# A change to a kernel

A Trainium2 kernel in raw Bass. Each change is traced through the code before it is run; then its result is given, and at the end why.

## The inputs

From the reference program:

~~~python
D_MODEL = 1024
BATCH = 1
SEQ = 2048
DEPTH = 1
CHUNK = 64
Q_BLOCK = 128
MIX_WIDTH = D_MODEL
DIFF_WIDTH = MIX_WIDTH // 2
HGRN_WIDTH = MIX_WIDTH - DIFF_WIDTH
DIFF_HEAD_DIM = 64
DIFF_HEADS = DIFF_WIDTH // (2 * DIFF_HEAD_DIM)
HGRN_EXPAND = 128
HGRN_HEADS = HGRN_WIDTH // HGRN_EXPAND
HGRN_DK = HGRN_EXPAND
HGRN_DV = HGRN_WIDTH // HGRN_HEADS
D_FF = ((8 * D_MODEL + 3 * 256 - 1) // (3 * 256)) * 256
NORM_EPS = 1e-6
IN_WIDTHS = (
    2 * DIFF_HEADS * DIFF_HEAD_DIM,
    2 * DIFF_HEADS * DIFF_HEAD_DIM,
    DIFF_HEADS * 2 * DIFF_HEAD_DIM,
    HGRN_HEADS * HGRN_DK,
    HGRN_HEADS * HGRN_DK,
    HGRN_HEADS * HGRN_DV,
    HGRN_HEADS * HGRN_DV,
)
D_IN = sum(IN_WIDTHS)
SPLIT_POINTS = tuple(int(v) for v in np.cumsum(IN_WIDTHS)[:-1])
kernel_name = "hymba_diffattn_hgrn2_trunk"
_drawn_inputs = setup_inputs
def setup_inputs(seed: int = 0) -> dict:
    key = jax.random.key(seed)
    ks = jax.random.split(key, 17)
    def normal(k, shape, scale):
        return jax.random.normal(k, shape, jnp.float32) * scale
    return {
        "x": normal(ks[0], (BATCH, SEQ, D_MODEL), 1.0),
        "attn_norm_g": 1.0 + normal(ks[1], (DEPTH, D_MODEL), 0.02),
        "w_in": normal(ks[2], (DEPTH, D_MODEL, D_IN), D_MODEL ** -0.5),
        "q_norm_g": 1.0 + normal(ks[3], (DEPTH, DIFF_HEAD_DIM), 0.02),
        "k_norm_g": 1.0 + normal(ks[4], (DEPTH, DIFF_HEAD_DIM), 0.02),
        "lambda_q1": normal(ks[5], (DEPTH, DIFF_HEAD_DIM), 0.1),
        "lambda_k1": normal(ks[6], (DEPTH, DIFF_HEAD_DIM), 0.1),
        "lambda_q2": normal(ks[7], (DEPTH, DIFF_HEAD_DIM), 0.1),
        "lambda_k2": normal(ks[8], (DEPTH, DIFF_HEAD_DIM), 0.1),
        "subln_g": 1.0 + normal(ks[9], (DEPTH, 2 * DIFF_HEAD_DIM), 0.02),
        "lower_bounds": normal(ks[10], (DEPTH, HGRN_HEADS * HGRN_DK), 0.1),
        "hgrn_norm_g": 1.0 + normal(ks[11], (DEPTH, HGRN_DV), 0.02),
        "w_out": normal(ks[12], (DEPTH, MIX_WIDTH, D_MODEL), MIX_WIDTH ** -0.5),
        "ffn_norm_g": 1.0 + normal(ks[13], (DEPTH, D_MODEL), 0.02),
        "w_gate": normal(ks[14], (DEPTH, D_MODEL, D_FF), D_MODEL ** -0.5),
        "w_up": normal(ks[15], (DEPTH, D_MODEL, D_FF), D_MODEL ** -0.5),
        "w_down": normal(ks[16], (DEPTH, D_FF, D_MODEL), D_FF ** -0.5),
    }
def setup_inputs(seed=0):
    import zlib
    import numpy as np
    out = dict(_drawn_inputs(seed))
    spreads = {}
    factors = {'q_norm_g': 4.432,
     'k_norm_g': 5.52,
     'lambda_q1': 8.0,
     'lambda_k2': 2.952,
     'subln_g': 4.934,
     'hgrn_norm_g': 6.869,
     'ffn_norm_g': 4.325}
    for name, (base, spread) in spreads.items():
        noise = np.random.default_rng([zlib.crc32(name.encode()), seed]).standard_normal(out[name].shape)
        drawn = base * np.exp(spread * noise) if base else spread * noise
        out[name] = __import__('jax').numpy.asarray(drawn.astype(out[name].dtype))
    for name, factor in factors.items():
        out[name] = (out[name] * factor).astype(out[name].dtype)
    return out
~~~

## The kernel

This version passes the check below. Parts that the changes do not touch are left out, as marked.

~~~python
import math
from contextlib import ExitStack
import concourse.bass as bass
from concourse import mybir
P = 128
D = 1024
SEQ = 2048
DH = 64
HEADS = 4
W = 512
D_FF = 2816
EPS = 1e-6
# ... lines 13 to 18 left out
KS = D // P
# ... lines 20 to 22 left out
FS = D_FF // P
OPERANDS = 7
# ... lines 25 to 32 left out
class Count:
    def __init__(self, sem, credit=0):
        self.sem, self.credit = sem, credit
    def wait(self, eng, value):
        eng.wait_ge(self.sem, value + self.credit)
# ... lines 38 to 49 left out
    def sb(self, name, shape, dt=F32):
        gap = -Alloc.used % LINE
        if gap and math.prod(shape[1:]) * 4 >= LINE:
            self.place(f"{name}_gap", [P, gap // 4], F32)
        return self.place(name, shape, dt)
    def bank(self, name):
        return self.ctx.enter_context(self.nc.psum_tensor(f"{self.prefix}_{name}", [P, 512], F32))
    def sem(self, name):
        return self.ctx.enter_context(self.nc.semaphore(f"{self.prefix}_{name}"))
# ... lines 59 to 79 left out
def make_level_masks(nc, pool, masks, work, made):
# ... lines 81 to 83 left out
    for m in range(masks.shape[1]):
# ... lines 85 to 88 left out
        view = work[:].rearrange("p (a n j) -> p a n j", a=chunks, j=j)
        for base, sign, end in ((0, 1, 0), (j - 1, -1, 1)):
            pool.wait_ge(made, steps + end + 1)
            nc.gpsimd.affine_select(out=view, in_=view, compare_op=ALU.is_ge, fill=0.0, base=base,
# ... lines 93 to 97 left out
def load_quadrants(sp, source, pair, dst, sem):
    view = source.rearrange("(s p) n -> p s n", p=P)
    for at, k, f in ((AT_A21, 0, 1), (AT_A22, 1, 1), (AT_A11, 0, 0), (AT_A12, 1, 0)):
        col = (2 * pair + f) * P
        sp.dma_start(dst[:, at], view[:, k * HALF_SLABS:(k + 1) * HALF_SLABS, col:col + P]).then_inc(sem, 16)
def sum_quadrants(nc, pool, f, made, done):
    nc.gpsimd.tensor_tensor(f[:, AT_S1], f[:, AT_A21], f[:, AT_A22], ALU.add).then_inc(made, 1)
    nc.gpsimd.tensor_tensor(f[:, AT_S3], f[:, AT_A11], f[:, AT_A21], ALU.subtract).then_inc(made, 1)
    pool.wait_ge(made, done + 1)
    nc.gpsimd.tensor_tensor(f[:, AT_S2], f[:, AT_S1], f[:, AT_A11], ALU.subtract).then_inc(made, 1)
    pool.wait_ge(made, done + 3)
    nc.gpsimd.tensor_tensor(f[:, AT_S4], f[:, AT_A12], f[:, AT_S2], ALU.subtract).then_inc(made, 1)
def store_ff_sums(sp, ff, q, ahead):
    half, q = divmod(q, FS)
    for at, src in zip((FF_S1, FF_S3, FF_S2, FF_S4), (ahead.ff_sum[:, 0, :], ahead.results[:, 1, :], ahead.ff_sum[:, 1, :], ahead.ff_sum[:, 2, :])):
        dst = ff[at][:, half * (SEQ // P // 4):(half + 1) * (SEQ // P // 4), q // 2, :]
        sp.dma_start(dst, src.rearrange("p (t n) -> p t n", n=P)).then_inc(ahead.ff_sums_stored, 16)
def sum_ff(nc, pool, ahead, done):
    a12, a21, a22, a11 = (ahead.results[:, n, :] for n in range(4))
    s1, s2, s4 = (ahead.ff_sum[:, n, :] for n in range(3))
    nc.gpsimd.tensor_tensor(s1, a21, a22, ALU.add).then_inc(ahead.ff_summed, 1)
    pool.wait_ge(ahead.ff_summed, done + 1)
    nc.gpsimd.tensor_tensor(a21, a11, a21, ALU.subtract).then_inc(ahead.ff_summed, 1)
    nc.gpsimd.tensor_tensor(s2, s1, a11, ALU.subtract).then_inc(ahead.ff_summed, 1)
    pool.wait_ge(ahead.ff_summed, done + 3)
    nc.gpsimd.tensor_tensor(s4, a12, s2, ALU.subtract).then_inc(ahead.ff_summed, 1)
def load_operand(sp, source, dst, sem):
    sp.dma_start(dst[:].bitcast(F32), source).then_inc(sem, 16)
class First:
    def __init__(self, a, landed, shared, lent):
        self.k_in, self.q_in, self.rf_in, self.rqk_in, self.small_in = landed
        self.shared, self.lent = shared, lent
        queries = lent[:, 1, :].rearrange("p (w m n) -> p w m n", w=2, m=2)
        self.q_hl, self.q_lh = queries[:, 0], queries[:, 1]
        self.v = lent[:, 0, :].bitcast(F32).rearrange("p (t n) -> p t n", n=P)
        self.k = a.sb("k", [P, 2, TB], F32R)
        self.rf = a.sb("rf", [P, HEADS, TB])
        self.lams = a.sb("lams", [P, 4, DH])
        self.g_col, self.rg_col = a.sb("g_col", [P, 1]), a.sb("rg_col", [P, 1])
# ... lines 137 to 146 stand in the diff
        self.ff_sum = a.sb("ff_sum", [P, 4, TB])
        last_full = self.full[:].rearrange("p (a b) s n -> p a (b s n)", a=2)
        self.w_raw = [t.rearrange("p (j n) -> p j n", j=2) for t in (shared[:, 0, :], shared[:, 1, :], last_full[:, 0], last_full[:, 1])]
        slabs = FS // 2
        operand = [lent[:, i, 0:slabs * P].rearrange("p (s n) -> p s n", n=P) for i in range(3)]
        self.f_raw, self.f_hi, self.f_lo = operand[0].bitcast(F32), operand[1], operand[2]
        self.w_hi, self.w_lo = (lent[:, i, slabs * P:slabs * P + 512] for i in (1, 2))
# ... lines 154 to 164 stand in the diff
def head_rows(scratch, h, base, tokens):
    return scratch[h * P + base:h * P + base + P, tokens].rearrange("(m p) n -> p m n", p=DH)
def load_queries(sp, mid, h, tokens, q_hl, q_lh, sem):
    for tile, names in ((q_hl, ("qk_hi", "qk_lo")), (q_lh, ("qk_lo", "qk_hi"))):
        for part, name in zip((slice(0, DH), slice(DH, P)), names):
            sp.dma_start(tile[part].bitcast(F32), head_rows(mid[name], h, 0, tokens)).then_inc(sem, 16)
def load_keys(sp, mid, h, tokens, dst, sem):
    for part, name in ((slice(0, DH), "qk_hi"), (slice(DH, P), "qk_lo")):
        sp.dma_start(dst[part].bitcast(F32), head_rows(mid[name], h, W, tokens)).then_inc(sem, 16)
def load_features(sp, scratch, b, dst, sem):
    sp.dma_start(dst, scratch[:, b * TB:(b + 1) * TB].rearrange("(h p) n -> p h n", p=P)).then_inc(sem, 16)
def project(nc, x, attn_g, w_in, q_g, k_g, ident, pair_sel, eps, out, masks, early, lambdas, subln_g, hgrn_g, w_out,
            out_operands):
    KH = KS // 2
    Q, K, V, HQ, HF, HI, HG = range(7)
    ORDER = (Q, K, HF, HQ, HG, HI, V)
    UNITS = 2 * len(ORDER)
    TOTAL = BLOCKS * UNITS
    GROUPS = BLOCKS * len(ORDER)
    SQUARE_UNIT, SCALE_UNIT = 4, 6
    FIRST_PIECE = 8
    SLABS = {8: (0, 1, 2), 10: (3, 4, 5), 12: (6, 7)}
    w_view = w_in.rearrange("(s p) n -> p s n", p=P)
# ... lines 188 to 191 left out
    with ExitStack() as ctx:
        a = Alloc(nc, ctx, "proj")
        x_tok = early.shared[:].rearrange("p a (b n) -> p (a b) n", n=D)
        junk = a.sb("junk", [P, D])
# ... lines 196 to 204 left out
        w_raw = [a.sb(f"w_raw{b}", [P, KH, W]) for b in range(2)]
        w_hi = [a.sb(f"w_hi{b}", [P, KH, W], F32R) for b in range(2)]
        w_lo = [a.sb(f"w_lo{b}", [P, KH, W], F32R) for b in range(2)]
# ... lines 208 to 227 left out
        w_in_sem = [a.sem(f"w_in{b}") for b in range(2)]
        w_hi_made = a.sem("w_hi_made")
        w_lo_made = a.sem("w_lo_made")
# ... lines 231 to 274 left out
        def _(sp):
            def load_x(nb, t):
                sp.dma_start(x_tok[:, t, :], x[nb * TB + t * P:nb * TB + (t + 1) * P, :]).then_inc(x_in[t], 16)
            def load_w(n):
                g, half = divmod(n % UNITS, 2)
                src = w_view[:, half * KH:(half + 1) * KH, ORDER[g] * W:(ORDER[g] + 1) * W]
                sp.dma_start(w_raw[n % 2][:], src).then_inc(w_in_sem[n % 2], 16)
# ... lines 282 to 287 left out
            def copy_out_operands():
                for at, k, d in ((AT_B11, 0, 0), (AT_B21, 1, 0), (AT_B22, 1, 1)):
                    rows, cols = slice(k * D // 2, (k + 1) * D // 2), slice(d * 512, (d + 1) * 512)
                    sp.dma_start(out_operands[at].rearrange("p (s n) -> p s n", n=512),
                                 w_out[rows, cols].rearrange("(s p) n -> p s n", p=P)).then_inc(copied, 16)
# ... lines 293 to 323 left out
            load_w(0)
            load_x(0, 2)
            load_x(0, 3)
            load_w(1)
# ... lines 328 to 331 left out
            for n in range(TOTAL):
                b, u = divmod(n, UNITS)
                if n + 2 < TOTAL:
                    sp.wait_ge(w_lo_made, n + 1)
                    load_w(n + 2)
# ... lines 337 to 360 left out
        def _(pool):
            make_level_masks(nc, pool, masks, mask_work, mask_step)
            pool.wait_ge(mask_step, 4 * masks.shape[1])
            for i in range(HALF_SLABS):
                pool.wait_ge(piece_in, 16 * (i + 1))
                nc.gpsimd.tensor_tensor(mask_work[:], b22, b12, ALU.subtract).then_inc(piece_made, 1)
                pool.wait_ge(piece_made, 4 * i + 1)
                nc.gpsimd.tensor_tensor(b12, b12, b11, ALU.subtract).then_inc(piece_made, 1)
                pool.wait_ge(piece_made, 4 * i + 2)
                nc.gpsimd.tensor_tensor(b22, b22, b12, ALU.subtract).then_inc(piece_made, 1)
                pool.wait_ge(piece_made, 4 * i + 3)
                nc.gpsimd.tensor_tensor(b21, b22, b21, ALU.subtract).then_inc(piece_made, 1)
        @block.scalar
        def _(act):
            def split_w(n):
# ... lines 376 to 380 left out
                nc.scalar.activation(w_hi[n % 2][:], w_raw[n % 2][:], ACT.Copy).then_inc(w_hi_made, 1)
# ... lines 382 to 388 left out
            def root_x(nb, tiles):
                act.wait_ge(squares_made, nb * SUB + tiles.stop)
                nc.scalar.activation(x_rms[:, tiles], x_sumsq[:, tiles], ACT.Sqrt, bias=eps[:], scale=1.0 / D).then_inc(x_rms_made, 1)
            def first_h_high(half, s):
                act.wait_ge(first_turned, half * KS + s // 2 * 2 + 2)
                src = first_banks[half][s // 2][:, s % 2 * 2 * P:(s % 2 + 1) * 2 * P]
                nc.scalar.activation(h_hi[0][:, s, half * 2 * P:(half + 1) * 2 * P], src, ACT.Copy,
                                     scale=g_col[:, s:s + 1]).then_inc(first_hi_made, 1)
            def h_high(nb, s):
                act.wait_ge(slab_turned, (nb - 1) * KS + s + 1)
                nc.scalar.activation(h_hi[nb % 2][:, s, :], turned[s % 2][:], ACT.Copy, scale=g_col[:, s:s + 1]).then_inc(h_hi_made, 1)
            def norm_high(gi):
# ... lines 401 to 405 left out
                for t in range(SUB):
                    act.wait_ge(norm_turned, T + t + 1)
                    dst = stage[gi % 2][0][:, :, t * P:(t + 1) * P].bitcast(F32R)
                    nc.scalar.activation(dst, qk_turned[t % 2][:].rearrange("p (c n) -> p c n", n=P), ACT.Copy,
                                         scale=gain).then_inc(norm_hi_made, 1)
            def finish(gi):
# ... lines 412 to 424 left out
                for t in range(SUB):
# ... lines 426 to 431 left out
                    else:
                        nc.scalar.activation(first[:, t, :], prod[t][:], ACT.Copy).then_inc(tile_read, 1)
# ... lines 434 to 449 left out
            for n in range(TOTAL):
                b, u = divmod(n, UNITS)
# ... lines 452 to 456 left out
                if b + 1 < BLOCKS:
# ... lines 458 to 461 left out
                    for s in SLABS.get(u, ()):
# ... lines 463 to 466 left out
        def _(dve):
            def split_w(n):
                dve.wait_ge(w_hi_made, n + 1)
                nc.vector.tensor_tensor(w_lo[n % 2][:], w_raw[n % 2][:], w_hi[n % 2][:].bitcast(F32), ALU.subtract).then_inc(w_lo_made, 1)
# ... lines 471 to 476 left out
            def first_h_low(half, s):
# ... lines 478 to 480 left out
                nc.vector.scalar_tensor_tensor(out=h_lo[0][:, s, tok], in0=src, scalar=g_col[:, s:s + 1],
                                               in1=h_hi[0][:, s, tok].bitcast(F32), op0=ALU.mult,
                                               op1=ALU.subtract).then_inc(first_lo_made, 1)
            def h_low(nb, s):
                dve.wait_ge(h_hi_made, (nb - 1) * KS + s + 1)
                nc.vector.scalar_tensor_tensor(out=h_lo[nb % 2][:, s, :], in0=turned[s % 2][:], scalar=g_col[:, s:s + 1],
                                               in1=h_hi[nb % 2][:, s, :].bitcast(F32), op0=ALU.mult,
                                               op1=ALU.subtract).then_inc(h_lo_made, 1)
            def norm_low(gi):
                T = QK_GROUPS.index(gi) * SUB
                gain = qk_gs[:, kind(gi):kind(gi) + 1]
                for t in range(SUB):
                    dve.wait_ge(norm_hi_made, T + t + 1)
                    tok = slice(t * P, (t + 1) * P)
                    last = nc.vector.scalar_tensor_tensor(out=stage[gi % 2][1][:, :, tok].bitcast(F32R),
                                                          in0=qk_turned[t % 2][:].rearrange("p (c n) -> p c n", n=P), scalar=gain,
                                                          in1=stage[gi % 2][0][:, :, tok], op0=ALU.mult, op1=ALU.subtract)
# ... lines 498 to 535 left out
            for n in range(TOTAL):
                b, u = divmod(n, UNITS)
# ... lines 538 to 544 left out
                if b + 1 < BLOCKS:
                    if u == SCALE_UNIT:
                        scale_x(rooted(b + 1), b + 1, slice(0, SUB))
                    for s in SLABS.get(u, ()):
# ... lines 549 to 552 left out
        def _(pe):
# ... lines 554 to 578 left out
            for n in range(TOTAL):
                b, u = divmod(n, UNITS)
                gi, half = n // 2, n % 2
                hi, lo, wh, wl = h_hi[b % 2], h_lo[b % 2], w_hi[half], w_lo[half]
                if u == 0 and b:
                    pe.wait_ge(h_lo_made, b * KS)
                pe.wait_ge(w_lo_made, n + 1)
                for t in range(SUB):
# ... lines 587 to 614 left out
                    if b + 1 < BLOCKS and t < len(SLABS.get(u, ())):
                        turn_slab(b + 1, SLABS[u][t])
        return stored[1].num
def mix_tokens(nc, mid, ident, eps, mask, mix, early, out_operands, first_full, first_full_in, first_b, first_b_in):
# ... lines 619 to 625 left out
    FILLS = ([("diagonal", h, n) for h in range(2) for n in range(HALF)]
# ... lines 627 to 694 left out
    def chunks_at(s):
        h, j = divmod(s, STEPS)
# ... lines 697 to 711 left out
    with ExitStack() as ctx:
# ... lines 713 to 801 left out
        def staged_at(h, c):
# ... lines 803 to 805 left out
            m, at = divmod(n - h * CHUNKS, TURNS)
# ... lines 807 to 813 left out
        def half(t, side):
            return t[:, side * HALF:(side + 1) * HALF, :].rearrange("p h n -> p (h n)")
        def runs_of(t, side, m, right):
            return half(t, side).rearrange("p (n s j) -> p n s j", s=2, j=1 << m)[:, :, right, :]
        def factor(side, m, right):
            pairs = HC * (C >> m + 1)
            src = whole[m][:, side * 2 * pairs:(side + 1) * 2 * pairs] if m else half(rf, side)
# ... lines 821 to 897 left out
        def _(pool):
# ... lines 899 to 914 left out
            for h in range(HEADS):
# ... lines 916 to 919 left out
                for side in range(2):
                    pool.wait_ge(fill_done, filled(h, fill_at("diagonal", side, HALF - 1)))
                    nc.gpsimd.tensor_tensor(half(rq, side), half(rq, side), half(rf, side), ALU.mult).then_inc(q_ready[side], 1)
                for m in range(LEVELS):
                    for side in range(2):
                        n = fill_at("level", side, m)
                        pool.wait_ge(fill_done, filled(h, n))
                        behind_combination(h, n)
                        if m:
                            pool.wait_ge(k_ready[side], h * LEVELS + m)
                        nc.gpsimd.tensor_tensor(runs_of(rk, side, m, 0), runs_of(rk, side, m, 0), factor(side, m, 0), ALU.mult).then_inc(k_ready[side], 1)
                        pool.wait_ge(q_ready[side], h * UPDATES + m + 1)
                        nc.gpsimd.tensor_tensor(runs_of(rq, side, m, 1), runs_of(rq, side, m, 1), factor(side, m, 1), ALU.mult).then_inc(q_ready[side], 1)
# ... lines 933 to 944 left out
        def _(act):
# ... lines 946 to 951 left out
            def take_group(s, g):
# ... lines 953 to 957 left out
                nc.scalar.activation(wt[k % WT][:, 0:n], turned[slot % 2][:, 0:n], ACT.Copy).then_inc(slot_taken, 1)
            def take_chunk(h, c):
# ... lines 960 to 966 left out
                nc.scalar.activation(staged_at(h, c), turned[slot % 2][:], ACT.Copy, scale=col[:]).then_inc(slot_taken, 1)
                act.wait_ge(slot_taken, slot + 1)
                act.sem_inc(staged, 1)
            def read_output(s):
                h, j = divmod(s, STEPS)
                act.wait_ge(group_used, WEIGH[s, groups_of(s) - 1] + 1)
                nc.scalar.activation(o_all[h % 2][:, j, :], out_bank[:, 0:P], ACT.Copy, scale=inv[:, s % 2, 0:1]).then_inc(o_read, 1)
# ... lines 974 to 977 left out
            def read_fill(h, n):
# ... lines 979 to 982 left out
                if kind == "k":
                    nc.scalar.activation(k_tok[:, c].rearrange("p h n -> p (h n)"), fill_bank[:], ACT.Copy).then_inc(fill_read, 1)
# ... lines 985 to 989 left out
                nc.scalar.activation(ro[:, c], fill_bank[:], ACT.Copy).then_inc(fill_read, 1)
# ... lines 991 to 997 left out
            def normalise(h, c):
                if c < TURNS:
                    act.wait_ge(o_rrms_made, h + 1)
                    for t in range(c * GROUP, (c + 1) * GROUP):
                        nc.scalar.activation(o_all[h % 2][:, t, :], o_all[h % 2][:, t, :], ACT.Copy, scale=o_rrms[:, t:t + 1]).then_inc(o_normed, 1)
                else:
# ... lines 1004 to 1006 left out
                    for t in range(CH):
                        part = ro[:, t, head * C:(head + 1) * C]
                        at = t * HEADS + head
                        nc.scalar.activation(part, part, ACT.Copy, scale=ro_rrms[:, at:at + 1]).then_inc(r_scaled, 1)
            act.wait_ge(chain, 2)
            nc.scalar.activation(lam_exps[:], lam_dots[:], ACT.Exp).then_inc(lam_exp_made, 1)
            for s in range(TOTAL + 2):
                h, j = divmod(s, STEPS)
# ... lines 1015 to 1043 left out
        def _(dve):
# ... lines 1045 to 1070 left out
            def read_fill(h, n):
                kind, side, at = FILLS[n]
# ... lines 1073 to 1076 left out
                if kind == "diagonal":
                    nc.vector.tensor_tensor(rscore[:, side * HALF + at], src.rearrange("p (c t) -> p c t", t=C),
                                            ident[:].unsqueeze(1).to_broadcast([P, CH, C]), ALU.mult).then_inc(fill_read, 1)
                elif kind == "level":
                    dve.wait_ge(fill_read, filled(h, n) - 1)
                    dst = rscore[:, side * HALF:(side + 1) * HALF].rearrange("p h c (n s j) -> p (h c n) s j", s=2, j=1 << at)[:, :, 1, :]
# ... lines 1083 to 1134 left out
            nc.vector.tensor_tensor(neg_lam[:], lam_exps[:, 1:2], lam_exps[:, 0:1], ALU.subtract).then_inc(chain, 1)
# ... lines 1136 to 1138 left out
            for s in range(TOTAL + 2):
                h, j = divmod(s, STEPS)
# ... lines 1141 to 1163 left out
        def _(pe):
# ... lines 1165 to 1194 left out
            def weigh(s, g):
                h, j = divmod(s, STEPS)
# ... lines 1197 to 1217 left out
            def fill(h, n):
                kind, side, at = FILLS[n]
# ... lines 1220 to 1225 left out
                if kind == "diagonal":
                    head = side * HALF + at
# ... lines 1228 to 1230 left out
                elif kind == "level":
                    pe.wait_ge(q_ready[side], h * UPDATES + at + 1)
                    if at:
                        pe.wait_ge(k_ready[side], h * LEVELS + at)
                    for hc in range(HC):
                        head, c = side * HALF + hc // CH, hc % CH
# ... lines 1237 to 1265 left out
            for s in range(TOTAL + 2):
                h, j = divmod(s, STEPS)
# ... lines 1268 to 1300 left out
def feed(nc, x, mix, ffn_g, w_gate, w_up, ident, eps, x_mid, out_operands, operands, ff, first_full, first_full_in,
         first_b, first_b_in, ahead, w_down):
    PAIRS = FS // 2
# ... lines 1304 to 1313 left out
    with ExitStack() as ctx:
# ... lines 1315 to 1362 left out
        ff_summed, stored, ff_sums_stored = ahead.ff_summed, ahead.stored, ahead.ff_sums_stored
# ... lines 1364 to 1395 left out
        def _(sp):
# ... lines 1397 to 1422 left out
            def operand_of(p, at):
                half, t = divmod(p, PER_TURN)
# ... lines 1425 to 1434 left out
            def ff_place(g, at):
                half, q = divmod(g - OUT_GROUPS, PER_HALF)
# ... lines 1437 to 1442 left out
            def store_sums(g):
                sp.wait_ge(ff_summed, 4 * (ups_before(g) + 1))
# ... lines 1445 to 1450 left out
            for g in range(GROUPS):
                p = turns(g)
                for pos in range(OPERANDS):
# ... lines 1454 to 1475 left out
                    if g == GROUPS - 1 and pos == 2:
                        sp.wait_ge(a_lo_made, 3 * (GROUPS - 1))
                        ahead.load_pieces(sp, w_down, (0, 1))
# ... lines 1479 to 1483 left out
                        ahead.load_pieces(sp, w_down, (2, 3))
# ... lines 1485 to 1492 left out
        def _(pool):
# ... lines 1494 to 1496 left out
            def differences(p):
# ... lines 1498 to 1501 left out
                nc.gpsimd.tensor_tensor(t3[:], b22, b12, ALU.subtract).then_inc(t_made, 1)
                pool.wait_ge(t_made, 4 * p + 1)
                nc.gpsimd.tensor_tensor(b12, b12, b11, ALU.subtract).then_inc(t_made, 1)
                pool.wait_ge(t_made, 4 * p + 2)
                pool.wait_ge(quads_stored, 16 * 3 * (p + 1))
                nc.gpsimd.tensor_tensor(b22, b22, b12, ALU.subtract).then_inc(t_made, 1)
                pool.wait_ge(t_made, 4 * p + 3)
                nc.gpsimd.tensor_tensor(b21, b22, b21, ALU.subtract).then_inc(t_made, 1)
            def ff_sums(g):
                done = 4 * ups_before(g)
                pool.wait_ge(used, 4 * (g + 1))
                if done:
                    pool.wait_ge(ff_sums_stored, 16 * done)
# ... lines 1515 to 1525 left out
        def _(act):
            def high(g, batch):
# ... lines 1528 to 1531 left out
                nc.scalar.activation(a_hi[:, first:end], full[g % 2][:, first:end], ACT.Copy).then_inc(a_hi_made, 1)
            def high_b(n, i):
                act.wait_ge(b_in[i], 16 * (n + 1))
                nc.scalar.activation(b_hi[i][:], b_lo[i].bitcast(F32), ACT.Copy).then_inc(b_hi_made, 1)
# ... lines 1536 to 1547 left out
            def copy_first(g):
                act.wait_ge(prod_done, OPERANDS * g + 1)
                if is_up(g) and g - 2 > OUT_GROUPS:
                    act.wait_ge(stored[TILE21], 16 * ups_before(g))
                    act.wait_ge(ff_summed, 4 * ups_before(g))
# ... lines 1553 to 1557 left out
                nc.scalar.activation(c21(g), x_bank[g % 2][:], ACT.Copy).then_inc(s1_made, 1)
            def root(p, f, tile):
# ... lines 1560 to 1565 left out
                nc.scalar.activation(rms[:, n:n + 1], sumsq[:, n:n + 1], ACT.Sqrt, bias=eps[:], scale=1.0 / D).then_inc(rms_made, 1)
            def scale(p, f):
                n = 2 * p + f
                act.wait_ge(rrms_made, 2 * p + 2 - f)
                nc.scalar.activation(h_tok[:, f, :], x_tok[:, f, :], ACT.Copy, scale=rrms[:, n:n + 1]).then_inc(h_scaled, 1)
            def read_slab(p, s):
# ... lines 1572 to 1576 left out
                for k in range(2):
                    slab = k * HALF_SLABS + s
                    nc.scalar.activation(quads[:, k, :, s, :], src[:, k], ACT.Copy, scale=g_col[:, slab:slab + 1]).then_inc(slab_read, 1)
# ... lines 1580 to 1609 left out
                    if pos == 4 and not opens_set(g) and g + 1 < GROUPS:
                        high(g + 1, 1)
                    if p is not None and pos - 1 in turned_after(g):
                        s = 2 * turned_after(g).index(pos - 1)
                        read_slab(p, s)
                        read_slab(p, s + 1)
                    if opens_set(g) and pos == 5:
                        high(g + 1, 0)
                    if g >= OUT_GROUPS and not is_up(g):
                        if pos == 5:
                            sigmoid(g, TILE21)
                            sigmoid(g, TILE11)
                        if pos == 6:
                            sigmoid(g, TILE22)
                    if pos == 6 and 0 < g < OUT_GROUPS:
                        root(g, 1, TILE22)
                    if closes_set(g) and pos in EARLY:
                        high_b(set_of(g) + 1, EARLY[pos])
                if opens_set(g):
                    high(g + 1, 1)
            act.wait_ge(prod_done, OPERANDS * (GROUPS - 1) + 2)
            for c, part in enumerate(ahead.parts):
# ... lines 1632 to 1638 stand in the diff
                first, end = ((0, 2), (2, 4), (4, 7))[batch]
                dve.wait_ge(a_hi_made, 3 * g + batch + 1)
                nc.vector.tensor_tensor(a_lo[:, first:end], full[g % 2][:, first:end], a_hi[:, first:end].bitcast(F32),
                                        ALU.subtract).then_inc(a_lo_made, 1)
            def low_b(n, i):
                dve.wait_ge(b_hi_made, OPERANDS * n + i + 1)
                nc.vector.tensor_tensor(b_lo[i], b_lo[i].bitcast(F32), b_hi[i][:].bitcast(F32), ALU.subtract).then_inc(b_lo_made, 1)
            def use(g, tile):
                if tile == TILE11:
                    dve.wait_ge(prod_done, OPERANDS * g + 6)
                else:
                    dve.wait_ge({TILE12: c12_made, TILE21: c21_made, TILE22: c22_made}[tile], g + 1)
                if g < OUT_GROUPS:
                    f, t = PLACE[tile]
                    dst = x_tok[:, f, t * TB:(t + 1) * TB]
                    dve.wait_ge(x_in[f], 16 * (g + 1))
                    nc.vector.tensor_tensor(dst, result(g, tile), dst, ALU.add).then_inc(used, 1)
                elif not is_up(g):
                    dve.wait_ge(sigmoid_made, 4 * ups_before(g) + tile + 1)
                    nc.vector.tensor_tensor(silu[:, tile, :], result(g, tile), silu[:, tile, :], ALU.mult).then_inc(used, 1)
                else:
                    dve.wait_ge(used, 4 * (g - 1) + tile + 1)
                    if tile == TILE11 and ups_before(g):
                        dve.wait_ge(stored[TILE11], 16 * ups_before(g))
                        dve.wait_ge(ff_summed, 4 * ups_before(g))
                    dst = ff11() if tile == TILE11 else result(g, tile)
                    nc.vector.tensor_tensor(dst, result(g, tile), silu[:, tile, :], ALU.mult).then_inc(used, 1)
            def make_u2(g):
                dve.wait_ge(prod_done, OPERANDS * g + 2)
                dve.wait_ge(s1_made, g + 1)
                if is_up(g) and ups_before(g):
                    dve.wait_ge(ff_sums_stored, 4 * 16 * ups_before(g))
# ... lines 1671 to 1673 left out
            def make_v2(g):
                dve.wait_ge(prod_done, OPERANDS * g + 4)
                if is_up(g) and ups_before(g):
                    dve.wait_ge(stored[TILE22], 16 * ups_before(g))
                    dve.wait_ge(ff_summed, 4 * ups_before(g))
# ... lines 1679 to 1681 left out
            def make_c21(g):
                dve.wait_ge(v2_made, g + 1)
                nc.vector.tensor_tensor(c21(g), c22(g), z_bank[:], ALU.subtract).then_inc(c21_made, 1)
            def make_c22(g):
                dve.wait_ge(prod_done, OPERANDS * g + 5)
                dve.wait_ge(c21_made, g + 1)
                nc.vector.tensor_tensor(c22(g), v_bank[:], c22(g), ALU.add).then_inc(c22_made, 1)
            def make_c12(g):
                dve.wait_ge(prod_done, OPERANDS * g + 7)
                dve.wait_ge(u2_made, g + 1)
                nc.vector.tensor_tensor(c12(g), v_bank[:], c12(g), ALU.add).then_inc(c12_made, 1)
            def invert(p, f):
                n, done = 2 * p + f, 2 * p + 2 - f
                dve.wait_ge(rms_made, done)
                nc.vector.reciprocal(rrms[:, n:n + 1], rms[:, n:n + 1]).then_inc(rrms_made, 1)
            def use_first():
                for tile in (TILE21, TILE11, TILE22):
                    use(0, tile)
            def low_ahead():
                dve.wait_ge(prod_done, OPERANDS * (GROUPS - 1) + 3)
                for c, part in enumerate(ahead.parts):
                    dve.wait_ge(ahead.f_hi_made, c + 1)
# ... lines 1704 to 1710 stand in the diff
            low(0, 1)
            low_b(0, 2)
            for g in range(GROUPS):
                p = turns(g)
                for pos in range(OPERANDS):
                    if pos == 0:
                        if p:
                            invert(p, 1)
                        if g:
                            make_c12(g - 1)
                            if g == 1:
                                use_first()
                                invert(0, 1)
                            use(g - 1, TILE12)
                        if p is not None:
                            invert(p, 0)
                        if not opens_set(g):
                            low(g, 2)
                    if pos == 2:
                        make_u2(g)
                    if g == GROUPS - 1 and pos == 4:
# ... lines 1732 to 1760 left out
        def _(pe):
            def right(side, n, s):
                if n:
                    return side.rearrange("p (t s n) -> p t s n", s=HALF_SLABS, n=P)[:, :, s, :]
                return side[:, s * TB:(s + 1) * TB].rearrange("p (t n) -> p t n", n=P)
# ... lines 1766 to 1802 left out
                        pe.matmul(dst, a_hi[:, pos, s, :], hi, start=opens and s == 0, stop=False, skip_group_check=True)
                        pe.matmul(dst, a_hi[:, pos, s, :], lo, start=False, stop=False, skip_group_check=True)
                        last = pe.matmul(dst, a_lo[:, pos, s, :], hi, start=False, stop=s == HALF_SLABS - 1, skip_group_check=True)
                    last.then_inc(prod_done, 1)
                    if p is not None and pos in turned_after(g):
                        s = 2 * turned_after(g).index(pos)
                        turn_slab(p, s)
                        turn_slab(p, s + 1)
def down(nc, ff, w_down, x_mid, y, stored, ahead):
    PAIRS = SEQ // P // 2
    SLABS = FS // 2
    COLS = 512
    B11, B21, T2, T3, T4, T1, B22 = range(OPERANDS)
    STEPS = OPERANDS * PAIRS
    PIECES = OPERANDS * SLABS
    RAWS = 5
    OUTS = len(stored)
    PARTS = ahead.parts
    UPS = FS
    ENDS = {B21: (0, 0), T4: (1, 0), T1: (1, 1), B22: (0, 1)}
    OPENS = (B11, T2, T4, T1)
    AHEAD = [(0, 1), (2,), (3,), (4, 5), (6,), (7,), (8, 9), (10,)]
# ... lines 1825 to 1831 stand in the diff
        f_raw = [ahead.f_raw, a.sb("f_raw1", [P, SLABS, P])[:]]
        f_hi = [ahead.f_hi, a.sb("f_hi1", [P, SLABS, P], F32R)[:]]
        f_lo = [ahead.f_lo, a.sb("f_lo1", [P, SLABS, P], F32R)[:]]
        v2 = [a.sb(f"v2{q}", [P, COLS])[:] for q in range(PAIRS)]
# ... lines 1836 to 1842 stand in the diff
        w_hi_made, w_lo_made, f_hi_made, f_lo_made = ahead.w_hi_made, ahead.w_lo_made, ahead.f_hi_made, ahead.f_lo_made
        tile_done = a.sem("tile_done")
        first_copied = a.sem("first_copied")
        x_added = a.sem("x_added")
        evicted = a.sem("evicted")
        block = ctx.enter_context(nc.Block())
        w_view = w_down.rearrange("(s j p) n -> p s j n", j=2, p=P)
# ... lines 1850 to 1855 stand in the diff
        def out_index(n):
            o, q = divmod(n, PAIRS)
            return list(ENDS).index(o) * PAIRS + q
        def out_place(n):
            o, q = divmod(n, PAIRS)
            row, col = ENDS[o]
            first = (2 * q + row) * P
            return slice(first, first + P), (left, right)[col]
        def pieces_at(n):
            o, q = divmod(n, PAIRS)
            return [(o + 1) * SLABS + k for k in AHEAD[q]] if o + 1 < OPERANDS else []
        def ends(n):
            return 0 <= n < STEPS and n // PAIRS in ENDS
        def x_adds_before(n):
            return sum(1 for e in range(n) if e // PAIRS in (T4, T1, B22))
        @block.sync
# ... lines 1872 to 1882 stand in the diff
                    if n >= 2:
                        sp.wait_ge(f_lo_made, len(PARTS) * (n - 2) + c + 1)
                    sp.dma_start(f_raw[n % 2][:, part, :], ff[o][:, q, part, :]).then_inc(f_in[n % 2 * len(PARTS) + c], 16)
            def load_x(n):
                rows, cols = out_place(n)
                e = out_index(n)
                if e >= OUTS:
                    sp.wait_ge(stored[e % OUTS], 16 * (e // OUTS))
                sp.dma_start(x_tile[e % OUTS][:], x_mid[rows, cols]).then_inc(x_in[e % OUTS], 16)
            def store(n):
                rows, cols = out_place(n)
                e = out_index(n)
                sp.wait_ge(evicted, n - PAIRS + 1)
                sp.dma_start(y[rows, cols], x_tile[e % OUTS][:]).then_inc(stored[e % OUTS], 16)
# ... lines 1897 to 1904 stand in the diff
                for i in pieces_at(n):
                    load_w(i)
            for n in range(STEPS):
                if n + 2 == PAIRS // 2:
                    for tile in range(3):
                        sp.wait_ge(ahead.stored[tile], 16 * UPS)
                    sp.wait_ge(ahead.ff_sums_stored, 4 * 16 * UPS)
                if n + 2 < STEPS:
                    load_f(n + 2)
                if ends(n + 1):
                    load_x(n + 1)
                for i in pieces_at(n + 2):
                    load_w(i)
                if ends(n - 2):
                    store(n - 2)
            store(STEPS - 2)
            store(STEPS - 1)
            for b in range(OUTS):
                sp.wait_ge(stored[b], 16 * len(range(b, len(ENDS) * PAIRS, OUTS)))
        @block.gpsimd
# ... lines 1925 to 1935 stand in the diff
                    nc.gpsimd.tensor_tensor(b12, b12, b11, ALU.subtract).then_inc(w_summed, 1)
                if o == T4:
                    nc.gpsimd.tensor_tensor(b22, b22, b21, ALU.subtract).then_inc(w_summed, 1)
                if o in (T2, T4):
                    pool.wait_ge(w_summed, done + SUMS[o] - 1)
                    nc.gpsimd.tensor_tensor(b22, b22, b12, ALU.subtract).then_inc(w_summed, 1)
            sum_ff(nc, pool, ahead, 4 * (UPS - 1))
            for i in range(PIECES):
                sums(i)
        @block.scalar
        def _(act):
            def split_w(i):
                o, k = divmod(i, SLABS)
# ... lines 1949 to 1959 stand in the diff
                    if n >= 2:
                        act.wait_ge(tile_done, n - 1)
                    nc.scalar.activation(f_hi[n % 2][:, part, :], f_raw[n % 2][:, part, :], ACT.Copy).then_inc(f_hi_made, 1)
            def copy_first(q):
                act.wait_ge(tile_done, q + 1)
                nc.scalar.activation(v2[q], prod[q][:], ACT.Copy).then_inc(first_copied, 1)
            for i in range(1, SLABS):
                split_w(i)
            for n in range(STEPS):
                if n + 1 < STEPS:
                    split_f(n + 1)
                if 1 <= n <= PAIRS:
                    copy_first(n - 1)
                for i in pieces_at(n):
                    split_w(i)
        @block.vector
# ... lines 1976 to 1984 stand in the diff
                    dve.wait_ge(f_hi_made, len(PARTS) * n + c + 1)
                    nc.vector.tensor_tensor(f_lo[n % 2][:, part, :], f_raw[n % 2][:, part, :],
                                            f_hi[n % 2][:, part, :].bitcast(F32), ALU.subtract).then_inc(f_lo_made, 1)
            def add_kept(n):
                o, q = divmod(n, PAIRS)
                e = out_index(n)
                kept = {T4: v2, T1: v2, B22: u2}[o][q]
                dve.wait_ge(x_in[e % OUTS], 16 * (e // OUTS + 1))
                dve.wait_ge(evicted, {T4: T3, T1: T3, B22: T2}[o] * PAIRS - PAIRS + q + 1)
                nc.vector.tensor_tensor(x_tile[e % OUTS][:], x_tile[e % OUTS][:], kept, ALU.add).then_inc(x_added, 1)
            def evict(n):
                o, q = divmod(n, PAIRS)
                if o == B11:
                    return
                dve.wait_ge(tile_done, n + 1)
                if o in ENDS:
                    e = out_index(n)
                    dst = other = x_tile[e % OUTS][:]
                    if o == B21:
                        dve.wait_ge(x_in[e % OUTS], 16 * (e // OUTS + 1))
                    else:
                        dve.wait_ge(x_added, x_adds_before(n) + 1)
                else:
                    dst, other = {T2: u2, T3: v2}[o][q], v2[q]
                    dve.wait_ge(first_copied, q + 1)
                    if o == T2 and q == 0:
                        for tile in range(3):
                            dve.wait_ge(ahead.stored[tile], 16 * UPS)
                        dve.wait_ge(ahead.ff_sums_stored, 4 * 16 * UPS)
                if o == T4:
                    nc.vector.tensor_tensor(dst, other, prod[q][:], ALU.subtract).then_inc(evicted, 1)
                else:
                    nc.vector.tensor_tensor(dst, prod[q][:], other, ALU.add).then_inc(evicted, 1)
            for i in range(1, SLABS):
                split_w(i)
            for n in range(STEPS):
                o, q = divmod(n, PAIRS)
# ... lines 2022 to 2031 left out
        def _(pe):
            for n in range(STEPS):
                o, q = divmod(n, PAIRS)
                hi, lo, wh, wl, dst = f_hi[n % 2], f_lo[n % 2], w_hi[o % 2], w_lo[o % 2], prod[q][:]
# ... lines 2036 to 2040 left out
                for s in range(SLABS):
                    for c, part in enumerate(PARTS):
                        if s == part.start:
                            pe.wait_ge(f_lo_made, len(PARTS) * n + c + 1)
                    if q == 0:
                        pe.wait_ge(w_lo_made, o * SLABS + s + 1)
                    pe.matmul(dst, hi[:, s, :], wh[s], start=opens and s == 0, stop=False, skip_group_check=True)
                    pe.matmul(dst, hi[:, s, :], wl[s], start=False, stop=False, skip_group_check=True)
                    last = pe.matmul(dst, lo[:, s, :], wh[s], start=False, stop=closes and s == SLABS - 1, skip_group_check=True)
                last.then_inc(tile_done, 1)
def hybrid_trunk_kernel(nc, x, attn_norm_g, w_in, q_norm_g, k_norm_g, lambda_q1, lambda_k1, lambda_q2, lambda_k2,
                        subln_g, lower_bounds, hgrn_norm_g, w_out, ffn_norm_g, w_gate, w_up, w_down, out):
# ... lines 2053 to 2060 left out
    mix = scratch("mix", (D, SEQ))
    x_mid = scratch("x_mid", (SEQ, D))
    out_operands = scratch("out_operands", (OPERANDS, P, HALF_SLABS * TB))
    operands = scratch("operands", (2, OPERANDS, P, HALF_SLABS * TB))
    ff = scratch("ff", (OPERANDS, P, SEQ // P // 2, FS // 2, P))
    with ExitStack() as ctx:
# ... lines 2067 to 2073 left out
        ahead_sems = [a.sem(f"ahead{n}") for n in range(Ahead.sems_needed())]
        make_constants(nc, ident, pair_sel, ones, eps)
        with ExitStack() as whole:
# ... lines 2077 to 2081 left out
            with ExitStack() as both:
                early = First(Alloc(nc, both, "early"), early_in, shared, lent)
                masks = Alloc(nc, both, "level").sb("masks", [P, HGRN_LEVELS, HEADS // 2 * TB // 2], mybir.dt.uint8)
                last_spent = project(nc, x[0], attn_norm_g[0], w_in[0], q_norm_g[0], k_norm_g[0], ident, pair_sel, eps, mid, masks,
# ... lines 2086 to 2089 left out
            ahead = Ahead(Alloc(nc, whole, "ahead"), ahead_sems, shared, lent)
            feed(nc, x[0], mix, ffn_norm_g[0], w_gate[0], w_up[0], ident, eps, x_mid, out_operands, operands, ff, first_full,
                 first_full_in, first_b, first_b_in, ahead, w_down[0])
            down(nc, ff, w_down[0], x_mid, out[0], y_stored, ahead)
_INS = ['x', 'attn_norm_g', 'w_in', 'q_norm_g', 'k_norm_g', 'lambda_q1', 'lambda_k1', 'lambda_q2', 'lambda_k2',
        'subln_g', 'lower_bounds', 'hgrn_norm_g', 'w_out', 'ffn_norm_g', 'w_gate', 'w_up', 'w_down']
# ... lines 2096 to 2114 left out
~~~

## The check

Each version is built for the chip and then run in the instruction-level simulator with its race detector on. The run must end, and the outputs must be finite and agree with the reference within bounds. A version can fail by a data race, a semaphore race, a deadlock, NaN or inf, wrong values, a read of memory that it has not written, or a refusal by the build. The simulator fills memory that was never written with NaN and refuses most reads of bytes that still belong to an earlier tile.

## Change 1, to the kernel above

~~~diff
--- before.py
+++ after.py
@@ -137,10 +137,10 @@
     def rows(self, t):
         return self.shared[:, t, :].rearrange("p (h n) -> p h n", n=TB)
 class Ahead:
-    PIECES = 4
+    PLACES = 4
     def __init__(self, a, sems, shared, lent):
-        self.w_in, self.f_in = sems[:self.PIECES], sems[self.PIECES:self.PIECES + 2]
-        self.w_hi_made, self.w_lo_made, self.f_hi_made, self.f_lo_made, self.ff_summed, self.ff_sums_stored = sems[self.PIECES + 2:-3]
+        self.w_in, self.f_in = sems[:FS // 2], sems[FS // 2:FS // 2 + 2]
+        self.w_hi_made, self.w_lo_made, self.f_hi_made, self.f_lo_made, self.ff_summed, self.ff_sums_stored = sems[FS // 2 + 2:-3]
         self.stored = sems[-3:]
         self.full = a.sb("full", [P, OPERANDS + 1, HALF_SLABS, P])
         self.results = a.sb("results", [P, 4, TB])
@@ -154,11 +154,15 @@
         self.parts = (slice(0, slabs // 2 + 1), slice(slabs // 2 + 1, slabs))
     @staticmethod
     def sems_needed():
-        return Ahead.PIECES + 2 + 6 + 3
-    def load_pieces(self, sp, w_down, pieces):
+        return FS // 2 + 2 + 6 + 3
+    def quarter(self, k):
+        j, side = divmod(k // self.PLACES, 2)
+        return self.w_raw[k % self.PLACES][:, j, side * 512:(side + 1) * 512]
+    def load_pieces(self, sp, w_down, places):
         view = w_down.rearrange("(s j p) n -> p s j n", j=2, p=P)
-        for k in pieces:
-            sp.dma_start(self.w_raw[k][:, 0, 0:512], view[:, k, 0, 0:512]).then_inc(self.w_in[k], 16)
+        for k in range(FS // 2):
+            if k % self.PLACES in places:
+                sp.dma_start(self.quarter(k), view[:, k, 0, 0:512]).then_inc(self.w_in[k], 16)
     def load_left(self, sp, ff):
         for c, part in enumerate(self.parts):
             sp.dma_start(self.f_raw[:, part, :], ff[FF_A11][:, 0, part, :]).then_inc(self.f_in[c], 16)
@@ -1632,7 +1636,7 @@
                 act.wait_ge(ahead.f_in[c], 16)
                 nc.scalar.activation(ahead.f_hi[:, part, :], ahead.f_raw[:, part, :], ACT.Copy).then_inc(ahead.f_hi_made, 1)
             act.wait_ge(ahead.w_in[0], 16)
-            nc.scalar.activation(ahead.w_hi, ahead.w_raw[0][:, 0, 0:512], ACT.Copy).then_inc(ahead.w_hi_made, 1)
+            nc.scalar.activation(ahead.w_hi, ahead.quarter(0), ACT.Copy).then_inc(ahead.w_hi_made, 1)
         @block.vector
         def _(dve):
             def low(g, batch):
@@ -1704,7 +1708,7 @@
                     nc.vector.tensor_tensor(ahead.f_lo[:, part, :], ahead.f_raw[:, part, :], ahead.f_hi[:, part, :].bitcast(F32),
                                             ALU.subtract).then_inc(ahead.f_lo_made, 1)
                 dve.wait_ge(ahead.w_hi_made, 1)
-                nc.vector.tensor_tensor(ahead.w_lo, ahead.w_raw[0][:, 0, 0:512], ahead.w_hi.bitcast(F32), ALU.subtract).then_inc(ahead.w_lo_made, 1)
+                nc.vector.tensor_tensor(ahead.w_lo, ahead.quarter(0), ahead.w_hi.bitcast(F32), ALU.subtract).then_inc(ahead.w_lo_made, 1)
             low(0, 0)
             low_b(0, 0)
             low_b(0, 1)
@@ -1825,7 +1829,7 @@
     assert len(AHEAD) == PAIRS
     with ExitStack() as ctx:
         a = Alloc(nc, ctx, "down")
-        w_raw = [*ahead.w_raw, *(a.sb(f"w_raw{b}", [P, 2, D])[:] for b in range(ahead.PIECES, RAWS))]
+        w_raw = [*ahead.w_raw, *(a.sb(f"w_raw{b}", [P, 2, D])[:] for b in range(ahead.PLACES, RAWS))]
         w_hi, w_lo = ([[first, *(t[:, k, :] for k in range(SLABS - 1))], [u[:, k, :] for k in range(SLABS)]]
                       for first, t, u in ((ahead.w_hi, a.sb("w_hi0", [P, SLABS - 1, COLS], F32R), a.sb("w_hi1", [P, SLABS, COLS], F32R)),
                                           (ahead.w_lo, a.sb("w_lo0", [P, SLABS - 1, COLS], F32R), a.sb("w_lo1", [P, SLABS, COLS], F32R))))
@@ -1836,7 +1840,7 @@
         u2 = [t[:, n, :] for t in (ahead.results, ahead.ff_sum) for n in range(4)]
         x_tile = [a.sb(f"x_tile{b}", [P, COLS]) for b in range(OUTS)]
         prod = [a.bank(f"prod{q}") for q in range(PAIRS)]
-        w_in = [*ahead.w_in, *(a.sem(f"w_in{b}") for b in range(ahead.PIECES, RAWS))]
+        w_in = [a.sem(f"w_in{b}") for b in range(RAWS)]
         f_in = [*ahead.f_in, *(a.sem(f"f_in{b}") for b in range(len(PARTS), 2 * len(PARTS)))]
         x_in = [a.sem(f"x_in{b}") for b in range(OUTS)]
         w_summed = a.sem("w_summed")
@@ -1850,6 +1854,19 @@
         left, right = slice(0, COLS), slice(COLS, D)
         LIES = {B11: (0, left), B21: (1, left), T2: (1, right), T3: (1, right), T4: (1, right), T1: (0, right), B22: (1, right)}
         SUMS = {B11: 0, B21: 0, T2: 2, T3: 1, T4: 3, T1: 1, B22: 0}
+        places = [i % ahead.PLACES if i < SLABS else i % RAWS for i in range(PIECES)]
+        def wait_for_piece(eng, i):
+            if i < SLABS:
+                eng.wait_ge(ahead.w_in[i], 16)
+            else:
+                eng.wait_ge(w_in[places[i]], 16 * places[SLABS:i + 1].count(places[i]))
+        def in_place_before(i):
+            return max(n for n in range(-1, i) if n < 0 or places[n] == places[i]) + 1
+        def raw_of(i):
+            if i < SLABS:
+                return ahead.quarter(i)
+            j, cols = LIES[i // SLABS]
+            return w_raw[places[i]][:, j, cols]
         def sums_through(i):
             o, k = divmod(i, SLABS)
             return SLABS * sum(SUMS[e] for e in range(o)) + SUMS[o] * (k + 1)
@@ -1872,11 +1889,11 @@
         def _(sp):
             def load_w(i):
                 o, k = divmod(i, SLABS)
-                if i >= RAWS:
-                    sp.wait_ge(w_lo_made, i - RAWS + 1)
+                if in_place_before(i):
+                    sp.wait_ge(w_lo_made, in_place_before(i))
                 j, cols = {B11: (0, left), B21: (1, left), T2: (slice(0, 2), slice(0, D)), T3: (slice(0, 2), right),
                            T4: (slice(0, 2), slice(0, D)), T1: (0, slice(0, D)), B22: (1, right)}[o]
-                sp.dma_start(w_raw[i % RAWS][:, j, cols], w_view[:, k, j, cols]).then_inc(w_in[i % RAWS], 16)
+                sp.dma_start(w_raw[places[i]][:, j, cols], w_view[:, k, j, cols]).then_inc(w_in[places[i]], 16)
             def load_f(n):
                 o, q = divmod(n, PAIRS)
                 for c, part in enumerate(PARTS):
@@ -1897,8 +1914,6 @@
             def store_last_sums():
                 sp.wait_ge(ahead.ff_summed, 4 * UPS)
                 store_ff_sums(sp, ff, 2 * FS - 1, ahead)
-            for i in range(ahead.PIECES, SLABS):
-                load_w(i)
             load_f(1)
             store_last_sums()
             for n in range(2):
@@ -1925,11 +1940,11 @@
         def _(pool):
             def sums(i):
                 o = i // SLABS
-                r = w_raw[i % RAWS]
+                r = w_raw[places[i]]
                 b11, b12, b21, b22 = r[:, 0, left], r[:, 0, right], r[:, 1, left], r[:, 1, right]
                 done = sums_through(i) - SUMS[o]
                 if SUMS[o]:
-                    pool.wait_ge(w_in[i % RAWS], 16 * (i // RAWS + 1))
+                    wait_for_piece(pool, i)
                 if o == T3:
                     nc.gpsimd.tensor_tensor(b22, b22, b12, ALU.subtract).then_inc(w_summed, 1)
                 if o in (T1, T2, T4):
@@ -1949,11 +1964,10 @@
                 if SUMS[o]:
                     act.wait_ge(w_summed, sums_through(i))
                 else:
-                    act.wait_ge(w_in[i % RAWS], 16 * (i // RAWS + 1))
+                    wait_for_piece(act, i)
                 if o >= 2:
                     act.wait_ge(tile_done, (o - 1) * PAIRS)
-                j, cols = LIES[o]
-                nc.scalar.activation(w_hi[o % 2][k], w_raw[i % RAWS][:, j, cols], ACT.Copy).then_inc(w_hi_made, 1)
+                nc.scalar.activation(w_hi[o % 2][k], raw_of(i), ACT.Copy).then_inc(w_hi_made, 1)
             def split_f(n):
                 for c, part in enumerate(PARTS):
                     act.wait_ge(f_in[n % 2 * len(PARTS) + c], 16 * (n // 2 + 1))
@@ -1976,9 +1990,8 @@
         def _(dve):
             def split_w(i):
                 o, k = divmod(i, SLABS)
-                j, cols = LIES[o]
                 dve.wait_ge(w_hi_made, i + 1)
-                nc.vector.tensor_tensor(w_lo[o % 2][k], w_raw[i % RAWS][:, j, cols], w_hi[o % 2][k].bitcast(F32),
+                nc.vector.tensor_tensor(w_lo[o % 2][k], raw_of(i), w_hi[o % 2][k].bitcast(F32),
                                         ALU.subtract).then_inc(w_lo_made, 1)
             def split_f(n):
                 for c, part in enumerate(PARTS):
~~~

### Trace

1. The hunks in order.
 - `Ahead`: `PIECES` becomes `PLACES = 4`; the `w_in` slice grows from 4 to `FS // 2` semaphores, and the later slices move along.
 - `sems_needed`, the new `quarter(k)`, and `load_pieces(places)`, which now loads 11 pieces into `w_raw[k % 4]`.
 - Feed, ACT and DVE tails: piece 0 is read through `quarter(0)`.
 - `down`: `w_raw` uses `PLACES`; `w_in` becomes five new semaphores.
 - `down` helpers: `places`, `wait_for_piece`, `in_place_before`, `raw_of`.
 - SP: `load_w` has a new wait and index; the loop over `load_w(4..10)` is removed.
 - Pool `sums`, ACT `split_w`: new index and wait; DVE `split_w`: new index.

2. Semaphore slices. FS = 22, so `FS // 2` = 11 and `sems_needed()` = 11 + 2 + 6 + 3 = 22. `w_in` is sems[0:11], `f_in` sems[11:13], the six-name unpack is sems[13:-3] = 13..18, six items, and `stored` is 19..21. Names and counts agree. Seven more semaphores live for the whole kernel and four more in `down`; the total cannot be formed from the printed lines, and the growth is small.

3. `quarter(k)`. `j, side = divmod(k // 4, 2)`: k = 0..3 gives j 0, side 0; 4..7 gives j 0, side 1; 8..10 gives j 1, side 0. Each `w_raw` view is [P, 2, 1024]: one row of `shared` holds HEADS * TB = 2048 floats, and `last_full[:, a]` is 4 * 4 * 128 = 2048. The slices end at 512 or 1024, within bounds. The pairs (k % 4, j, side) all differ for 0..10, so no two pieces share bytes. The source `view[:, k, 0, 0:512]` has s = 11, j = 0, and is B11's piece for each k: [P, 512] on both sides.

4. Do the larger loads overwrite weights that the last groups still read? One operand slot of `full` is 4 * 128 = 512 floats, exactly a quarter. Places 0 and 1 fill slots 0, 1, 2 (k = 0, 4, 8) and 4, 5, 6 (k = 1, 5, 9) of `shared`. Before the change only slots 0 and 4 were written here, so four more slots are exposed.
 The guard is `sp.wait_ge(a_lo_made, 3 * (GROUPS - 1))`. `low` increments once per batch over (0,2), (2,4), (4,7), after waiting for `a_hi_made` of the same batch. That value therefore means that ACT and DVE have finished slots 0..6 of every group before the last. The line that binds `full[0]` to `shared` is left out, but `ahead.full` is the one called `last_full`, and the buffers alternate as `full[g % 2]`; the other, which ends with group GROUPS - 2, is then `shared`. No later group loads it. Slot 7 is not an operand of a matmul, and no quarter lands there. The guard covers all the new slots.

5. Places 2 and 3 fill, in `last_full`, slots 0, 1, 2 (k = 2, 6, 10) and 4, 5 (k = 3, 7). The wait before `ahead.load_pieces(sp, w_down, (2, 3))` is left out. What can be derived: the passing code already wrote slot 4 there, which batch 2 = (4, 7) of the last group reads. That batch carries the last count: ACT and DVE are strict FIFO by the Trainium skill's page on TensorE's queue, and DVE waits `a_hi_made >= 3 * g + batch + 1`, so the batches go 0, 1, 2. A wait that protects slot 4 also protects slots 0..3 and, being one instruction with slot 4, slot 5. Closed as far as the printed lines go.

6. Are the quarters written before they are read? Piece 0: ACT waits `ahead.w_in[0]` at 16, then copies `quarter(0)`; DVE waits `w_hi_made` 1. Pieces 1..10: ACT in `down` runs `wait_for_piece`, which for i < 11 waits `ahead.w_in[i]` at 16; exactly one DMA increments each. That full 16 means all data landed, as the Trainium skill's DMA page has it, and no two DMAs share the semaphore. DVE follows by `w_hi_made >= i + 1`. Operands are SBUF fp32 of [P, 512] for ACT and DVE, as before.

7. Reuse in `down`. `places` is 0,1,2,3,0,1,2,3,0,1,2 for i = 0..10, then i % 5. `in_place_before`:
 - i = 11, place 1: the latest earlier is 9, wait `w_lo_made` 10. The B21 load goes to j 1, left, exactly `quarter(9)`'s bytes, which piece 9's split has released.
 - i = 12, place 2: latest 10, wait 11.
 - i = 13, place 3: latest 7, wait 8.
 - i = 14, place 4: none, the maximum is -1, result 0, no wait; nothing has used that buffer in `down`.
 - i = 15, place 0: latest 8, wait 9.
 - i = 16, place 1: latest 11, wait 12, which equals the old i - 4.
 - i = 76, place 1: latest 71, wait 72.
 Earlier pieces of a place have smaller indices, so `w_lo_made`, which rises in piece order on DVE, covers them too. Pool's reads and in-place writes precede ACT's through `w_summed`, and ACT's precede DVE's.

8. `down`'s `w_in` counts. For i = 11 the list `places[11:12]` contains place 1 once: 16. For i = 16: `places[11:17]` = 1,2,3,4,0,1, two: 32. For 76, place 1 occurs at 11, 16, ..., 76, 14 times: 224, matching the fourteen DMAs on that semaphore. A second DMA on a place starts only after `w_lo_made` of the previous piece, so after its wait was met; two in-flight DMAs never share one. The new semaphores start at 0, and the pieces before 11 increment `ahead.w_in` only.

9. Can SP block for ever? With the 4..10 loop gone, SP issues `load_f(1)` and `store_last_sums`, then `load_w(11)` waiting for `w_lo_made` 10, and `load_w(12)` for 11. ACT's first work is `for i in range(1, SLABS): split_w(i)`; for o = 0 it needs only `ahead.w_in[i]`, whose DMAs were issued in feed, and no `tile_done`. DVE's first loop needs only `w_hi_made`. Both reach 11 without SP. `store_last_sums` waits for `ff_summed`, made by Pool's `sum_ff` before its pieces. From i = 16 the waits equal those of the old code. No cycle.

10. Remaining readers. `sums` on Pool acts only where `SUMS[o]`, that is o >= 2, so i >= 22; it takes `w_raw[places[i]]`, the index `load_w` wrote. `raw_of(i)` for i >= 11 uses `LIES`, and B21 and B22 lie where their loads write: (1, left), (1, right). The removed `j, cols` lines had no other printed use in those functions. Matmul still waits `w_lo_made >= o * SLABS + s + 1`. `w_raw4` remains the one `w_raw` buffer allocated in `down`, so SBUF does not grow.

11. Weighing. The counts, the places and the start of SP all close. The riskiest access is the write of `shared` slots 1, 2, 5, 6 during the last group, closed by `sp.wait_ge(a_lo_made, 3 * (GROUPS - 1))`; the twin load into `last_full` rests on an unseen wait that must already have covered slot 4. No fault is found, and the forecast is that the version passes.

Verdict before the run: it passes the check (chance of passing: 88 in 100).

### Result

The version passed the check. It also gave the right result on a Trainium2 chip.

## Why change 1 passed

A near version failed with a semaphore race:

~~~text
SemaphoreRace: Activation (I-22618) waits for semaphore $115 all_ahead2 >= 16, which can be met by SP (I-13225) (incremented it to 16) and also by SP (I-13229) (incremented it to 48): on hardware the wait may pass after either.
~~~

From that version to this one (the hunks that bear on the fault; one other is left out):

~~~diff
--- before.py
+++ after.py
@@ -140,6 +140,6 @@
     PLACES = 4
     def __init__(self, a, sems, shared, lent):
-        self.w_in, self.f_in = sems[:self.PLACES], sems[self.PLACES:self.PLACES + 2]
-        self.w_hi_made, self.w_lo_made, self.f_hi_made, self.f_lo_made, self.ff_summed, self.ff_sums_stored = sems[self.PLACES + 2:-3]
+        self.w_in, self.f_in = sems[:FS // 2], sems[FS // 2:FS // 2 + 2]
+        self.w_hi_made, self.w_lo_made, self.f_hi_made, self.f_lo_made, self.ff_summed, self.ff_sums_stored = sems[FS // 2 + 2:-3]
         self.stored = sems[-3:]
         self.full = a.sb("full", [P, OPERANDS + 1, HALF_SLABS, P])
@@ -155,5 +155,5 @@
     @staticmethod
     def sems_needed():
-        return Ahead.PLACES + 2 + 6 + 3
+        return FS // 2 + 2 + 6 + 3
     def quarter(self, k):
         j, side = divmod(k // self.PLACES, 2)
@@ -163,5 +163,5 @@
         for k in range(FS // 2):
             if k % self.PLACES in places:
-                sp.dma_start(self.quarter(k), view[:, k, 0, 0:512]).then_inc(self.w_in[k % self.PLACES], 16)
+                sp.dma_start(self.quarter(k), view[:, k, 0, 0:512]).then_inc(self.w_in[k], 16)
     def load_left(self, sp, ff):
         for c, part in enumerate(self.parts):
@@ -1841,5 +1841,5 @@
         x_tile = [a.sb(f"x_tile{b}", [P, COLS]) for b in range(OUTS)]
         prod = [a.bank(f"prod{q}") for q in range(PAIRS)]
-        w_in = [*ahead.w_in, *(a.sem(f"w_in{b}") for b in range(ahead.PLACES, RAWS))]
+        w_in = [a.sem(f"w_in{b}") for b in range(RAWS)]
         f_in = [*ahead.f_in, *(a.sem(f"f_in{b}") for b in range(len(PARTS), 2 * len(PARTS)))]
         x_in = [a.sem(f"x_in{b}") for b in range(OUTS)]
@@ -1856,5 +1856,9 @@
         SUMS = {B11: 0, B21: 0, T2: 2, T3: 1, T4: 3, T1: 1, B22: 0}
         places = [i % ahead.PLACES if i < SLABS else i % RAWS for i in range(PIECES)]
-        counts = [places[:i + 1].count(places[i]) for i in range(PIECES)]
+        def wait_for_piece(eng, i):
+            if i < SLABS:
+                eng.wait_ge(ahead.w_in[i], 16)
+            else:
+                eng.wait_ge(w_in[places[i]], 16 * places[SLABS:i + 1].count(places[i]))
         def in_place_before(i):
             return max(n for n in range(-1, i) if n < 0 or places[n] == places[i]) + 1
@@ -1961,5 +1965,5 @@
                     act.wait_ge(w_summed, sums_through(i))
                 else:
-                    act.wait_ge(w_in[places[i]], 16 * counts[i])
+                    wait_for_piece(act, i)
                 if o >= 2:
                     act.wait_ge(tile_done, (o - 1) * PAIRS)
~~~

Eleven loads are now issued in `feed` with no wait between loads of the same place. The easiest break was their completion count. Place 2 takes pieces 2, 6 and 10. In the near version all three incremented `self.w_in[k % self.PLACES]`, so `all_ahead2` rose to 16, 32 and 48, and ACT waited for `16 * counts[i]`. The message names that wait at 16 and two SP increments of it, to 16 and to 48. They are likely the loads of pieces 2 and 10, and the wait likely piece 2's split.

The rule is in the message, and the DMA skill page agrees: with DMAs in flight on one semaphore and nothing that orders their increments, an intermediate total does not show which has landed, so a wait for one of them at such a total can be met by another.

Here `.then_inc(self.w_in[k], 16)` gives each early piece its own semaphore, `FS // 2` = 11 of them, and `eng.wait_ge(ahead.w_in[i], 16)` can be met by one DMA only. Later pieces use five new semaphores, counted from `places[SLABS:i + 1]`. They may share one by place, because `load_w` first waits for `w_lo_made` up to `in_place_before(i)`, so the previous load's wait has already been met. The waits on `ahead.w_in` and on the new `w_in` therefore never mix.

The trace in hindsight. The forecast was right. Step 6 decided it with "exactly one DMA increments each" and "no two DMAs share the semaphore"; step 8 did the same for the later pieces, and its 14 DMAs and 224 recount.

Step 10 is false in "that is o >= 2, so i >= 22": `SUMS` also holds `B22: 0`, so Pool acts for o 2 to 5, i 22 to 65. Pieces 66 to 76 are waited for by ACT through `wait_for_piece`, so nothing fails.

Steps 4 and 5 rested on left-out lines: which buffer `full[0]` is, and the wait before `ahead.load_pieces(sp, w_down, (2, 3))`. The passing run found no race on those bytes, which settles both doubts for the simulator.

To carry over. When a prefetch puts several DMAs in flight where one was before, check that each has its own semaphore, or that every increment a wait does not count is ordered after that wait or after the increments it counts; without that, an intermediate total per place does not tell which load has landed.
